# A change to a kernel

A Trainium2 kernel in raw Bass for eight cores. Each change is traced through the code before it is run; then its result is given, and at the end why.

## The inputs

From the reference program:

~~~python
D_MODEL = 1024
BATCH = 4
SEQ = 4096
DEPTH = 1
N_META = 16
MIX_WIDTH = D_MODEL
ATTN_WIDTH = MIX_WIDTH // 2
POOL_WIDTH = MIX_WIDTH - ATTN_WIDTH
ATTN_HEADS = 4
ATTN_VDIM = ATTN_WIDTH // ATTN_HEADS
ATTN_QKDIM = ATTN_VDIM // 2
POOL_WINDOWS = (2, 4, 8, 16)
POOL_GROUPS = len(POOL_WINDOWS)
POOL_GDIM = POOL_WIDTH // POOL_GROUPS
N_EXPERTS = 16
EC_CAPACITY_FACTOR = 2
D_FF_EXPERT = 2816
Q_BLOCK = 128
EPS = 1e-6
IN_WIDTH = 4 * ATTN_HEADS * ATTN_QKDIM + ATTN_WIDTH + POOL_WIDTH
def setup_inputs(seed: int = 0) -> dict:
    key = jax.random.key(seed)
    ks = jax.random.split(key, 16)
    f32 = jnp.float32
    nrm = lambda k, s, sc: jax.random.normal(k, s, f32) * sc
    return {
        "x": jax.random.normal(ks[0], (BATCH, SEQ, D_MODEL), f32),
        "meta_tokens": nrm(ks[1], (N_META, D_MODEL), 1.0),
        "g_mix": 1.0 + nrm(ks[2], (DEPTH, D_MODEL), 0.02),
        "w_in": nrm(ks[3], (DEPTH, D_MODEL, IN_WIDTH), D_MODEL ** -0.5),
        "lam_vecs": nrm(ks[4], (DEPTH, 4, ATTN_QKDIM), 0.1),
        "subln_gain": 1.0 + nrm(ks[5], (DEPTH, ATTN_VDIM), 0.02),
        "pool_w": nrm(ks[6], (DEPTH, POOL_GROUPS, POOL_GDIM, POOL_GDIM), POOL_GDIM ** -0.5),
        "pool_scale": 1.0 + nrm(ks[7], (DEPTH, POOL_WIDTH), 0.02),
        "w_o": nrm(ks[8], (DEPTH, MIX_WIDTH, D_MODEL), MIX_WIDTH ** -0.5),
        "g_ffn": 1.0 + nrm(ks[9], (DEPTH, D_MODEL), 0.02),
        "router_w": nrm(ks[10], (DEPTH, D_MODEL, N_EXPERTS), D_MODEL ** -0.5),
        "w_gate": nrm(ks[11], (DEPTH, N_EXPERTS, D_MODEL, D_FF_EXPERT), D_MODEL ** -0.5),
        "w_up": nrm(ks[12], (DEPTH, N_EXPERTS, D_MODEL, D_FF_EXPERT), D_MODEL ** -0.5),
        "w_down": nrm(ks[13], (DEPTH, N_EXPERTS, D_FF_EXPERT, D_MODEL), D_FF_EXPERT ** -0.5),
        "g_final": 1.0 + nrm(ks[14], (D_MODEL,), 0.02),
    }
~~~

## The kernel

This version passes the check below. Parts that the changes do not touch are left out, as marked.

~~~python
from contextlib import ExitStack
import math
import numpy as np
import ml_dtypes
import concourse.bass as bass
import concourse.mybir as mybir
from concourse.bass_utils import run_bass_kernel_spmd
F32 = mybir.dt.float32
BF16 = mybir.dt.bfloat16
I32 = mybir.dt.int32
ALU = mybir.AluOpType
AF = mybir.ActivationFunctionType
AX = mybir.AxisListType
D = 1024
L = 4112
NT = 33
LP = NT * 128
NE = 16
CAP = 514
FF = 2816
NF = FF // 128
NP = NF // 2
EPS = 1e-6
LAM_INIT = 0.2
SLOT_TILES = [(2, 128), (130, 128), (258, 128), (386, 128), (0, 2)]
NBLK = 33
RING, NSTG = 14, 6
TOTAL = NE * NBLK
STEPS = 88
BISECT_ITERS = 26
WINDOWS = (2, 4, 8, 16)
CH = 384
NCH = LP // CH
QB = 3
HORD = (3, 0, 2, 1)
NPT, NTMP = 7, 4
class Eng:
    def __init__(self, nc, e):
        self.nc = nc
        self.e = e
        self.passed = {}
    def wait_ge(self, sem, v):
        if v > self.passed.get(sem.num, 0):
            self.passed[sem.num] = v
            self.e.wait_ge(sem, v)
class Sems:
    def __init__(self, nc):
        self.nc = nc
        self.by = {}
    def __getitem__(self, name):
        if name not in self.by:
            self.by[name] = self.nc.alloc_semaphore(name="s_" + name)
        return self.by[name]
def slope(h):
    return 2.0 ** (-2.0 * (h + 1))
def proj_units():
    order, at = [], {}
# ... lines 58 to 66 left out
        at[u] = (k, by, n[by])
# ... lines 68 to 70 left out
    before, after = [], []
    for kb in range(NT):
# ... lines 73 to 81 left out
TILE_STEPS = ([(0, "aT"), (1, "aE")] + [(3 + i, "w%d" % i) for i in range(4)] + [(7 + i, "w%d" % (4 + i)) for i in range(4)]
              + [(8, "h0"), (12, "h1"), (13, "sq"), (14, "n2"), (17, "t0"), (18, "t1"), (19, "e0"), (20, "e1"),
                 (21, "l0"), (22, "l1"), (24, "mx"), (25, "ex"), (26, "sm")])
TILE_SLOTS = 27
def attn_schedule():
    pairs, phases, order_s, order_e, chunk_slots = [], [], [], [], []
    for c in range(NCH):
        first = len(order_s)
        for h in HORD:
            ph = attn_phases(c, h)
            outer = []
            for i, items in enumerate(ph):
                P = len(phases)
# ... lines 95 to 165 left out
def block_casts():
    at, due, n = [], {}, {"castA": 0, "castD": 0}
    for b in range(RING):
        n["castA"] += 1
        at.append(("castA", n["castA"]))
    b = RING
    for step in range(NE * STEPS):
        if b < TOTAL and block_last_step(b - RING) < step:
            eng = "castD" if b % 2 else "castA"
            n[eng] += 1
            at.append((eng, n[eng]))
            due[(eng, step)] = b
            b += 1
    assert b == TOTAL
    return at, due
def build():
    nc = bass.Bass("TRN2", target_bir_lowering=False)
    S = Sems(nc)
    def din(name, shape, dt=F32):
        return nc.dram_tensor(name, list(shape), dt, kind="ExternalInput").ap()
    hx = din("hx", [LP, D])
# ... lines 187 to 213 left out
    out = nc.dram_tensor("out", [4096, D], F32, kind="ExternalOutput").ap()
    accs = [nc.dram_tensor(f"acc{i}", [LP, 512], F32, kind="Internal").ap() for i in range(2)]
    n2d = nc.dram_tensor("n2d", [LP, D], BF16, kind="Internal").ap()
    pTd = nc.dram_tensor("pTd", [512, LP], BF16, kind="Internal").ap()
    pTd_v = pTd.rearrange("(g p) t -> p g t", p=128)
    w_in_v = w_in.rearrange("(c p) n -> p c n", p=128)
    w_o_v = w_o.rearrange("(c p) n -> p c n", p=128)
    p_order, p_at = proj_units()
    pairs, phases, order_s, order_e, slots_ = attn_schedule()
    s_at = {p: i for i, p in enumerate(order_s)}
    e_at = {p: i for i, p in enumerate(order_e)}
    d_at = {}
    for p in order_s:
        if pairs[p]["kind"] == "d":
            d_at[p] = len(d_at)
    d_of = {i: p for p, i in d_at.items()}
    unit_phase = [i for i, ph in enumerate(phases) if ph["end"]]
    cast_at, cast_due = block_casts()
    def m_free(u):
        i = m_at[u]
        if i == 0:
            return None
        kind, k = m_uses[i - 1]
        if kind == "q":
            return S["qt"], k + 1
        if kind == "sq":
            return S["tl"], k + 1
        if kind == "wo":
            return S["h1a"], k + 1
        if kind == "tr":
            return S["n2c%d" % (k % 2)], k // 2 + 1
        return S["lge"], k + 1
    with ExitStack() as g_:
        def sb(name, shape, dt=F32, es=g_):
            return es.enter_context(nc.sbuf_tensor("sb_" + name, list(shape), dt))
        def ps(name, shape, dt=F32, es=g_):
            return es.enter_context(nc.psum_tensor("ps_" + name, list(shape), dt))
# ... lines 251 to 268 left out
        P = ps("P", [128, 8, 512])
# ... lines 270 to 277 left out
        with s1:
            KT = sb("KT", [128, 4, LP], BF16, s1)
            QT = sb("QT", [128, 4, LP], BF16, s1)
            Vx = sb("Vx", [128, NT * 520], BF16, s1)
            V = Vx[:].rearrange("p (j h d) -> p j h d", j=NT, h=4)
# ... lines 283 to 285 left out
            with ExitStack() as sa:
# ... lines 287 to 291 left out
                UB = [sb(f"UB{i}", [128, 400], F32, sa) for i in range(6)]
                tA = sb("tA", [128, 400], F32, sa)
                tB = sb("tB", [128, 400], F32, sa)
                tC = sb("tC", [128, 384], F32, sa)
                pooled = [sb(f"pooled{i}", [128, CH], BF16, sa) for i in range(4)]
                pTc = [sb(f"pTc{i}", [128, 4, CH + 8], BF16, sa) for i in range(2)]
                nT = [sb(f"nT{i}", [128, 8, CH], BF16, sa) for i in range(2)]
                xt = [sb(f"xt{i}", [128, D], F32, sa) for i in range(2)]
                nt = [sb(f"nt{i}", [128, D], BF16, sa) for i in range(2)]
                ssqA = sb("ssqA", [128, NT], F32, sa)
                rstdA = sb("rstdA", [128, NT], F32, sa)
            with ExitStack() as sq_:
                PT = [sb(f"PT{i}", [128, 2, CH], BF16, sq_) for i in range(NPT)]
                tmp = [sb(f"tmp{i}", [128, 2, CH], F32, sq_) for i in range(NTMP)]
                acc = [sb(f"acc{i}", [128, 2, 387], F32, sq_) for i in range(2)]
                fill = sb("fill", [128, 768], F32, sq_)
                rden = sb("rden", [128, 2, QB], F32, sq_)
                tdif = sb("tdif", [128, QB, 128], F32, sq_)
                dif = sb("dif", [128, QB, 128], F32, sq_)
                ssqD = sb("ssqD", [128, QB], F32, sq_)
                rstdD = sb("rstdD", [128, QB], F32, sq_)
                aB = [sb(f"aB{i}", [128, QB, 512], BF16, sq_) for i in range(2)]
                aT = sb("aT", [128, 4, 128], BF16, sq_)
                wo = sb("wo", [128, 8, D], BF16, sq_)
                stgB = [sb(f"stgB{i}", [128, 2048], F32, sq_) for i in range(2)]
                xr = sb("xr", [128, D], F32, sq_)
                pTt = [sb(f"pTt{i}", [128, 4, 128], BF16, sq_) for i in range(2)]
                h1t = sb("h1t", [128, D], F32, sq_)
                n2f = sb("n2f", [128, D], F32, sq_)
                n2b = sb("n2b", [128, D], BF16, sq_)
                n2T = sb("n2T", [128, 8, 128], F32, sq_)
                ssq2 = sb("ssq2", [128, 1], F32, sq_)
                rstd2 = sb("rstd2", [128, 1], F32, sq_)
                lg = sb("lg", [128, NE], F32, sq_)
                mx = sb("mx", [128, 1], F32, sq_)
                se = sb("se", [128, 1], F32, sq_)
        SC = [P[:, 0:2, :], P[:, 2:4, :]]
        OA = P[:, 4:6, :]
        M0, M1 = P[:, 6, :], P[:, 7, :]
        early_loads = [(identb, identb_d), (gmix, gmix_rep_d)]
        const_loads = [(pw_f, pool_w.rearrange("g c d -> c g d")), (lam_rep, lam_rep_d), (corr, corr_d), (pscale_col, pscale_col_d),
                       (vones, vones_d), (astrip, astrip_d), (kbias, kbias_d), (qexp, qexp_d), (subln, subln_rep_d), (identf, identf_d),
                       (onesf, onesf_d), (ltri, ltri_d), (iota_s, iota_d), (toka, toka_d), (tokb, tokb_d), (validm, validm_d),
                       (vm1, vm1_d), (gffn_col, gffn_col_d), (rw_f, router_w.rearrange("(c p) n -> p c n", p=128))]
        NCONST = 16 * len(const_loads)
# ... lines 337 to 344 left out
        B = [P[:, i, :] for i in range(8)]
# ... lines 346 to 351 left out
        OH = [sb(f"OH{i}", [128, 3, 128], BF16) for i in range(4)]
# ... lines 353 to 363 left out
        NFB = 2 * NSTG
# ... lines 365 to 369 left out
        EV = {"act": "evA", "dve": "evD"}
        NEVA = max(n for (k, by, n) in p_at.values() if by == "act")
        NEVD = max(n for (k, by, n) in p_at.values() if by == "dve")
        PRJ = NCH * 15
        def xbank(ex, k):
            return B[(6 * ex + k) % 8]
        def cast_done(E, b):
            sem, n = cast_at[b]
            E.wait_ge(S[sem], n)
        def block_free(E, b):
            ex, i = divmod(b, NBLK)
            if i < 22:
                sem = "ud" if (i % 4 >= 2 if i < 20 else i == 21) else "gd"
                E.wait_ge(S[sem], 44 * ex + (8 * (i // 4) + 8 if i < 20 else 44))
            elif i < 32:
                E.wait_ge(S["wd"], 10 * ex + i - 21)
            else:
                E.wait_ge(S["dn"], 10 * (ex + 1))
        def cast_block(E, e, b, copy):
            E.wait_ge(S["d_w%d" % (b % NSTG)], 16 * (b // NSTG + 1))
            if b >= RING:
                block_free(E, b - RING)
            copy(Wr[b % RING][:], stg[b % NSTG][:]).then_inc(S[cast_at[b][0]], 1)
        def tokens_end(E):
            E.wait_ge(S["aff"], NT)
            E.wait_ge(S["lge"], NT)
            E.wait_ge(S["lgd"], NT)
            E.wait_ge(S["d_h1s"], 32 * NT)
            E.wait_ge(S["d_n2"], 16 * NT)
        def first_pass_end(E):
            E.wait_ge(S["prj"], PRJ)
            E.wait_ge(S["poolmm"], 4 * NCH)
            E.wait_ge(S["evA"], NEVA)
            E.wait_ge(S["evD"], NEVD)
            E.wait_ge(S["pooled"], 4 * NCH)
        def score_free(E, t):
            if t >= 2:
                p = order_s[t - 2]
                if p in d_at:
                    E.wait_ge(S["bi"], d_at[p] + 1)
                else:
                    E.wait_ge(S["ex"], e_at[p] + 1)
        def sync_program(e):
            E = Eng(nc, e)
            def load_x(g):
                if g >= 2:
                    E.wait_ge(S["nt"], g - 1)
                e.dma_start(out=xt[g % 2][:], in_=hx[g * 128:(g + 1) * 128, :]).then_inc(S["d_xt%d" % (g % 2)], 16)
            def pool_rows_out(c):
                t0 = max(0, c * CH - 8)
                o0 = t0 - (c * CH - 8)
                n = CH + 8 if c == NCH - 1 else CH
                E.wait_ge(S["evA"], p_at[(c, "P", 3)][2])
                E.wait_ge(S["pz"], 9)
                e.dma_start(out=pTd_v[:, :, t0:t0 + n - o0], in_=pTc[c % 2][:, :, o0:n]).then_inc(S["d_ps%d" % (c % 2)], 16)
# ... lines 425 to 440 left out
                    pool_rows_out(c - 1)
            pool_rows_out(NCH - 1)
            first_pass_end(E)
            for i in range(4):
                if i >= 2:
                    E.wait_ge(S["wo"], i - 1)
                e.dma_start(out=stgB[i % 2][:].rearrange("p (c n) -> p c n", c=8), in_=w_o_v[:, :, 256 * i:256 * (i + 1)]).then_inc(S["d_wo%d" % (i % 2)], 16)
            for sl in slots_:
                for g, what in sl["tile"]:
                    if what == "aT":
                        if g:
                            E.wait_ge(S["h1a"], 2 * g)
                        e.dma_start(out=xr[:], in_=hx[g * 128:(g + 1) * 128, :]).then_inc(S["d_xr"], 16)
                        if g == 0:
                            E.wait_ge(S["d_ps0"], 16 * 6)
                            E.wait_ge(S["d_ps1"], 16 * 5)
                        if g >= 2:
                            E.wait_ge(S["wod"], 2 * (g - 1))
                        e.dma_start(out=pTt[g % 2][:], in_=pTd_v[:, :, g * 128:(g + 1) * 128]).then_inc(S["d_pT%d" % (g % 2)], 16)
                    elif what == "h1":
                        E.wait_ge(S["h1a"], 2 * g + 2)
                        for half in range(2):
                            e.dma_start(out=accs[half][g * 128:(g + 1) * 128, :],
                                        in_=h1t[:, half * 512:(half + 1) * 512]).then_inc(S["d_h1s"], 16)
                    elif what == "n2":
                        E.wait_ge(S["n2b"], g + 1)
                        e.dma_start(out=n2d[g * 128:(g + 1) * 128, :], in_=n2b[:]).then_inc(S["d_n2"], 16)
            tokens_end(E)
            e.dma_start(out=gfin[:], in_=gfin_rep_d).then_inc(S["d_gf"], 16)
# ... lines 470 to 493 left out
            def load_h(j):
                if j >= NFB:
                    E.wait_ge(S["d_of%d" % (j % NFB)], 16 * (j // NFB))
                for half in range(2):
                    e.dma_start(out=fb[j % NFB][:, half * 512:(half + 1) * 512],
                                in_=accs[half][j * 128:(j + 1) * 128, :]).then_inc(S["d_hf%d" % (j % NFB)], 16)
# ... lines 500 to 510 left out
        def pool_program(e):
            E = Eng(nc, e)
            roots = [0]
            def root(to, frm, eps, done):
                n = frm.shape[1]
                e.tensor_scalar(out=to, in0=frm, scalar1=eps, scalar2=None, op0=ALU.add).then_inc(S["rt0"], 1)
                roots[0] += 1
                E.wait_ge(S["rt0"], roots[0])
                e.tensor_tensor(out=to, in0=to, in1=mhalf[:, 0:n], op=ALU.pow).then_inc(done, 1)
            def rows_scale(g):
                E.wait_ge(S["sqA"], g + 1)
                root(rstdA[:, g:g + 1], ssqA[:, g:g + 1], D * EPS, S["rsA"])
            e.memset(epsc[:], EPS).then_inc(S["pz"], 1)
            e.memset(mhalf[:], -0.5).then_inc(S["pz"], 1)
            for i in range(6):
                e.memset(UB[i][:], 0.0).then_inc(S["pz"], 1)
            e.memset(pTc[0][:, :, CH:CH + 8], 0.0).then_inc(S["pz"], 1)
            E.wait_ge(S["pz"], 9)
            for g in range(3):
                rows_scale(g)
            E.wait_ge(S["d_const"], NCONST)
            E.wait_ge(S["wcA"], 4)
            E.wait_ge(S["wcD"], 4)
            for h in range(4):
                e.tensor_copy(out=V[:, :, h, 128], in_=vones[:]).then_inc(S["vo"], 1)
            for g in range(3, NT):
                rows_scale(g)
            first_pass_end(E)
            scales = []
            for t, sl in enumerate(slots_):
                if scales and scales[0][0] <= t:
                    u = scales.pop(0)[1]
                    E.wait_ge(S["po"], 11 * u + 9)
                    E.wait_ge(S["ab"], u)
                    root(rstdD[:], ssqD[:], 128 * EPS, S["rsD"])
                scales += [(t + 3, unit_phase.index(k)) for k in sl["end"] if phases[k]["end"]]
                for g, what in sl["tile"]:
                    if what == "sq":
                        E.wait_ge(S["sq2"], g + 1)
                        if g:
                            E.wait_ge(S["n2f"], g)
                        root(rstd2[:], ssq2[:], D * EPS, S["rs2"])
                    elif what == "n2":
                        E.wait_ge(S["n2f"], g + 1)
                        if g:
                            E.wait_ge(S["d_n2"], 16 * g)
                        e.tensor_copy(out=n2b[:], in_=n2f[:]).then_inc(S["n2b"], 1)
            tokens_end(E)
            e.memset(xg[:], 0.0).then_inc(S["mz"], 1)
            e.memset(hidT[:], 0.0).then_inc(S["mz"], 1)
            E.wait_ge(S["mz"], 2)
            def gather(ex):
                E.wait_ge(S["idx"], ex + 1)
                for st, (s0, ns) in enumerate(SLOT_TILES):
                    if ex:
                        E.wait_ge(S["tr3"], (ex - 1) * 5 + st + 1)
                    e.indirect_dma_start(
                        out=xg[0:ns, st, :], out_offset=None, in_=n2d,
                        in_offset=bass.IndirectOffsetOnAxis(ap=idxi[ex % 3][0:ns, st:st + 1], axis=0),
                    ).then_inc(S["d_g%d" % st], 16)
# ... lines 571 to 588 left out
        def tensor_program(e):
            E = Eng(nc, e)
            E.wait_ge(S["d_early"], 32)
            def norm_transposes(g):
                bt = (M0, M1)[g % 2].bitcast(BF16).rearrange("p (c n) -> p c n", c=8)
                E.wait_ge(S["nt"], g + 1)
                if g >= 2:
                    E.wait_ge(S["nT"], g - 1)
                for cc in range(8):
                    i = e.transpose(out=bt[:, cc, :], in_=nt[g % 2][:, cc * 128:(cc + 1) * 128], identity=identb[:])
                i.then_inc(S["tr"], 1)
            def unit_bank(u):
                k = p_at[u][0]
                if k >= 6:
                    _, by, n = p_at[p_order[k - 6]]
                    E.wait_ge(S[EV[by]], n)
                return P[:, k % 6, :]
            def pool_products(c):
                for gi in range(4):
                    to = unit_bank((c, "P", gi))
                    E.wait_ge(S["pooled"], 4 * c + gi + 1)
                    e.matmul(to[:, 0:CH], lhsT=pw_b[:, gi, :], rhs=pooled[gi][:], start=True, stop=True).then_inc(S["poolmm"], 1)
            for g in range(QB):
                norm_transposes(g)
# ... lines 613 to 658 left out
            def tile_step(g, what):
# ... lines 660 to 668 left out
                elif what[0] == "w":
                    k = int(what[1])
                    half, q = divmod(k, 4)
                    if k == 0:
                        E.wait_ge(S["aTe"], g + 1)
                        E.wait_ge(S["wo"], 4)
                        if g:
                            E.wait_ge(S["lge"], g)
# ... lines 677 to 683 left out
                elif what[0] == "t":
                    hb = int(what[1])
                    E.wait_ge(S["n2f"], g + 1)
                    E.wait_ge(S["h1a"], 2 * g + 1 + hb)
                    pv = (M1, M0)[hb].rearrange("p (c n) -> p c n", c=4)
                    for cc in range(4):
                        i = e.transpose(out=pv[:, cc, :], in_=n2f[:, (hb * 4 + cc) * 128:(hb * 4 + cc + 1) * 128], identity=identf[:])
                    i.then_inc(S["tr2"], 1)
                elif what[0] == "l":
                    hb = int(what[1])
                    E.wait_ge(S["n2c"], 2 * g + 1 + hb)
                    for cc in range(4 * hb, 4 * hb + 4):
                        i = e.matmul(M1[:, 0:NE], lhsT=n2T[:, cc, :], rhs=rw_g[:, cc, :], start=cc == 0, stop=cc == 7)
                    if hb:
                        i.then_inc(S["lgd"], 1)
            for t, sl in enumerate(slots_):
                if sl["S"] is not None:
                    p = pairs[sl["S"]]
                    q = slice(p["c"] * CH + 128 * p["qa"], p["c"] * CH + 128 * (p["qa"] + p["qn"]))
                    score_free(E, t)
                    for m in range(2):
                        i = e.matmul(SC[t % 2][:, m, 128 * p["qa"]:128 * (p["qa"] + p["qn"])], lhsT=KT[64 * m:64 * m + 64, p["h"], p["kb"] * 128:(p["kb"] + 1) * 128],
                                     rhs=QT[64 * m:64 * m + 64, p["h"], q], start=True, stop=True)
                    i.then_inc(S["sc"], 1)
                for a in sl["AV"]:
                    p = pairs[order_e[a]]
                    E.wait_ge(S["ex"], a + 1)
                    if p["first"] and p["phase"]:
                        E.wait_ge(S["ev"], p["phase"])
                    for m in range(2):
                        for b in range(p["qa"], p["qa"] + p["qn"]):
                            i = e.matmul(OA[:, m, 129 * b:129 * b + 129], lhsT=PT[a % NPT][:, m, 128 * b:128 * (b + 1)], rhs=V[:, p["kb"], p["h"], 0:129],
                                         start=p["first"] and b == p["qa"], stop=p["last"], skip_group_check=True)
                    i.then_inc(S["avd"], 1)
                for g, what in sl["tile"]:
                    tile_step(g, what)
            tokens_end(E)
            for it in range(BISECT_ITERS):
                E.wait_ge(S["cnt"], it + 1)
                e.matmul(B[0][:, 0:NE], lhsT=onesf[:], rhs=cntp[:], start=True, stop=True).then_inc(S["cntmm"], 1)
            E.wait_ge(S["cnt"], BISECT_ITERS + 1)
            e.matmul(B[0][:, 0:NE], lhsT=ltri[:], rhs=cntp[:], start=True, stop=True).then_inc(S["cntmm"], 1)
            E.wait_ge(S["mz"], 2)
            def slots(ex, k, to):
                K = 11 * ex + k
                E.wait_ge(S["bld"], K + 1)
                for jj in range(3):
                    j = 3 * k + jj
                    i = e.matmul(to[:, 0:25], lhsT=OH[K % 4][:, jj, :], rhs=R5[ex % 2][:, j, :, :].rearrange("p a v -> p (a v)"),
                                 start=j == 0, stop=j == NT - 1)
                i.then_inc(S["cmm"], 1)
            def rows_transposed(ex, st, to):
                bt = to[:].bitcast(BF16).rearrange("p (c n) -> p c n", c=8)
                E.wait_ge(S["d_g%d" % st], 16 * (ex + 1))
                if st:
                    E.wait_ge(S["xgT"], 5 * ex + st)
                for cc in range(8):
                    i = e.transpose(out=bt[:, cc, :], in_=xg[:, st, cc * 128:(cc + 1) * 128], identity=identb[:, :])
                i.then_inc(S["tr3"], 1)
# ... lines 743 to 817 left out
        def vector_program(e):
            E = Eng(nc, e)
            def norm(g):
                E.wait_ge(S["sqA"], g + 1)
                E.wait_ge(S["d_xt%d" % (g % 2)], 16 * (g // 2 + 1))
                E.wait_ge(S["rsA"], g + 1)
                if g >= 2:
                    E.wait_ge(S["tr"], g - 1)
                e.scalar_tensor_tensor(out=nt[g % 2][:], in0=xt[g % 2][:], scalar=rstdA[:, g:g + 1], in1=gmix[:], op0=ALU.mult, op1=ALU.mult).then_inc(S["nt"], 1)
            def window_sums(c, gi, n):
                w = WINDOWS[gi]
# ... lines 829 to 856 left out
                if c in (0, NCH - 1):
                    cs = slice(8, 16) if c == 0 else slice(L - 8 - (c * CH - 8), L - (c * CH - 8))
                    e.tensor_tensor(out=tC[:, cs], in0=tC[:, cs], in1=corr[:, gi, 0 if c == 0 else 8:8 if c == 0 else 16], op=ALU.mult).then_inc(S["win"], 1)
                    n += 1
                    E.wait_ge(S["win"], n)
                if c:
                    E.wait_ge(S["poolmm"], 4 * (c - 1) + gi + 1)
                e.scalar_tensor_tensor(out=pooled[gi][:], in0=tC[:], scalar=1.0 / w, in1=ug[:, 8:392], op0=ALU.mult, op1=ALU.subtract).then_inc(S["pooled"], 1)
                return n
            wcasts = [wkq[:, :, 0, :, 0, :], wkq[:, :, 0, :, 1, :], wvu[:, :, 512:768], wvu[:, :, 768:1024],
                      wkq[:, :, 1, :, 0, :], wkq[:, :, 1, :, 1, :], wvu[:, :, 0:256], wvu[:, :, 256:512]]
            def weight(i):
                E.wait_ge(S["d_ws%d" % (i % 4)], 16 * (i // 4 + 1))
                src = stgA[i % 4].rearrange("p (c n) -> p c n", c=8)
                if i in (0, 4):
                    src = stgA[i % 4].rearrange("p (c h d) -> p c h d", c=8, h=4)
                e.tensor_copy(out=wcasts[i], in_=src).then_inc(S["wcD"], 1)
            E.wait_ge(S["d_early"], 32)
            e.tensor_scalar(out=gmix[:], in0=gmix[:], scalar1=32.0, scalar2=None, op0=ALU.mult).then_inc(S["gm"], 1)
            E.wait_ge(S["gm"], 1)
            norm(0)
# ... lines 878 to 882 left out
            lam4 = lam_rep.rearrange("p (i w k) -> p i w k", i=2, w=2)
            e.tensor_tensor(out=lamt[:], in0=lam4[:, :, 0, :], in1=lam4[:, :, 1, :], op=ALU.mult).then_inc(S["lam"], 1)
            E.wait_ge(S["lam"], 1)
            e.tensor_reduce(out=lam2[:], in_=lamt[:], axis=AX.X, op=ALU.add).then_inc(S["lam"], 1)
# ... lines 887 to 892 left out
            e.tensor_scalar(out=neglam[:], in0=neglam[:], scalar1=-LAM_INIT, scalar2=None, op0=ALU.add).then_inc(S["lam"], 1)
            e.tensor_scalar(out=subln[:], in0=subln[:], scalar1=(1.0 - LAM_INIT) * math.sqrt(128.0), scalar2=None, op0=ALU.mult).then_inc(S["lam"], 1)
            for cc in range(8):
                e.tensor_scalar(out=rw_g[:, cc, :], in0=rw_f[:, cc, :], scalar1=gffn_col[:, cc:cc + 1], scalar2=None, op0=ALU.mult).then_inc(S["rwg"], 1)
            nwin = 0
            E.wait_ge(S["pz"], 9)
            for c in range(NCH):
# ... lines 900 to 902 left out
                for gi in range(4):
# ... lines 904 to 912 left out
                    E.wait_ge(S["prj"], 15 * c + 4 + gi + 1)
                    e.tensor_copy(out=UB[k % 6][:, 16:400], in_=P[:, bk % 6, 0:CH]).then_inc(S["evD"], 1)
                if c + 1 < NCH:
                    norm(3 * c + 5)
# ... lines 917 to 923 left out
            def phase_end(k):
                ph = phases[k]
                u = sum(1 for x in unit_phase if x < k)
                A = acc[u % 2]
# ... lines 928 to 957 left out
            def unit_step(u, k):
# ... lines 959 to 961 left out
                if k == 0:
# ... lines 963 to 965 left out
                    E.wait_ge(S["po"], n + 1)
                    e.tensor_scalar(out=rden[:, 1, :], in0=rden[:, 1, :], scalar1=neglam[:], scalar2=None, op0=ALU.mult).then_inc(S["po"], 1)
                    E.wait_ge(S["po"], n + 2)
                    e.tensor_tensor(out=tdif[:], in0=A4[:, 1, :, 0:128], in1=rden[:, 1, :].unsqueeze(2).to_broadcast([128, QB, 128]), op=ALU.mult).then_inc(S["po"], 1)
                elif k == 1:
                    E.wait_ge(S["po"], n + 3)
                    for b in range(QB):
                        e.scalar_tensor_tensor(out=dif[:, b, :], in0=A4[:, 0, b, 0:128], scalar=rden[:, 0, b:b + 1], in1=tdif[:, b, :],
                                               op0=ALU.mult, op1=ALU.add).then_inc(S["po"], 1)
                elif k == 2:
                    E.wait_ge(S["po"], n + 6)
                    for b in range(QB):
                        e.scalar_tensor_tensor(out=tdif[:, b, :], in0=dif[:, b, :], scalar=1.0, in1=dif[:, b, :], op0=ALU.mult, op1=ALU.mult,
                                               accum_out=ssqD[:, b:b + 1]).then_inc(S["po"], 1)
                else:
                    E.wait_ge(S["rsD"], u + 1)
# ... lines 982 to 988 left out
                        else:
                            i.then_inc(S["ab"], 1)
            def tile_step(g, what):
                if what == "aE":
                    E.wait_ge(S["aTd"], g + 1)
                    if g:
                        E.wait_ge(S["wod"], 2 * g)
                    e.tensor_copy(out=aT[:], in_=M0.bitcast(BF16).rearrange("p (c n) -> p c n", c=8)[:, 0:4, :]).then_inc(S["aTe"], 1)
                elif what[0] == "h":
                    half = int(what[1])
                    E.wait_ge(S["d_xr"], 16 * (g + 1))
                    E.wait_ge(S["wod"], 2 * g + half + 1)
                    if g:
                        E.wait_ge(S["d_h1s"], 32 * g)
                        E.wait_ge(S["n2f"], g)
                    e.tensor_tensor(out=h1t[:, half * 512:(half + 1) * 512], in0=(M1, M0)[half], in1=xr[:, half * 512:(half + 1) * 512], op=ALU.add).then_inc(S["h1a"], 1)
                elif what == "sq":
                    E.wait_ge(S["h1a"], 2 * g + 2)
                    if g:
                        E.wait_ge(S["tr2"], 2 * g)
                        E.wait_ge(S["n2b"], g)
                    e.scalar_tensor_tensor(out=n2f[:], in0=h1t[:], scalar=1.0, in1=h1t[:], op0=ALU.mult, op1=ALU.mult, accum_out=ssq2[:]).then_inc(S["sq2"], 1)
                elif what == "n2":
                    E.wait_ge(S["rs2"], g + 1)
                    e.tensor_scalar(out=n2f[:], in0=h1t[:], scalar1=rstd2[:], scalar2=32.0, op0=ALU.mult, op1=ALU.mult).then_inc(S["n2f"], 1)
                elif what[0] == "e" and what != "ex":
                    hb = int(what[1])
                    E.wait_ge(S["tr2"], 2 * g + hb + 1)
                    if g:
                        E.wait_ge(S["lgd"], g)
                    e.tensor_copy(out=n2T[:, 4 * hb:4 * hb + 4, :], in_=(M1, M0)[hb].rearrange("p (c n) -> p c n", c=4)).then_inc(S["n2c"], 1)
                elif what == "mx":
                    E.wait_ge(S["lgd"], g + 1)
                    if g:
                        E.wait_ge(S["lge"], g)
                    e.tensor_reduce(out=mx[:], in_=M1[:, 0:NE], axis=AX.X, op=ALU.max).then_inc(S["mx"], 1)
                    E.wait_ge(S["mx"], 2 * g + 1)
                    e.tensor_scalar(out=mx[:], in0=mx[:], scalar1=-1.0, scalar2=None, op0=ALU.mult).then_inc(S["mx"], 1)
                elif what == "sm":
                    E.wait_ge(S["lge"], g + 1)
                    e.reciprocal(out=se[:], in_=se[:]).then_inc(S["sm"], 1)
                    E.wait_ge(S["sm"], 2 * g + 1)
                    e.tensor_scalar(out=lg[:], in0=lg[:], scalar1=se[:], scalar2=None, op0=ALU.mult).then_inc(S["sm"], 1)
                    E.wait_ge(S["sm"], 2 * g + 2)
                    e.scalar_tensor_tensor(out=aff_all[:, g, :], in0=lg[:], scalar=validm[:, g:g + 1], in1=vm1[:, g:g + 1].to_broadcast([128, NE]),
                                           op0=ALU.mult, op1=ALU.add).then_inc(S["aff"], 1)
            later = []
            wide = False
            for t, sl in enumerate(slots_):
                if sl["S"] is not None and sl["S"] in d_at:
                    p = pairs[sl["S"]]
                    k = d_at[sl["S"]]
                    j = p["kb"] - 3 * p["c"]
                    E.wait_ge(S["sc"], t + 1)
                    if k >= NTMP:
                        E.wait_ge(S["ex"], e_at[d_of[k - NTMP]] + 1)
                    e.scalar_tensor_tensor(out=tmp[k % NTMP][:], in0=astrip[:, 256 - 128 * j:256 - 128 * j + CH].unsqueeze(1).to_broadcast([128, 2, CH]),
                                           scalar=slope(p["h"]), in1=SC[t % 2][:, :, 0:CH], op0=ALU.mult, op1=ALU.add).then_inc(S["bi"], 1)
                for k in sl["end"]:
                    phase_end(k)
# ... lines 1049 to 1057 left out
                if t in (2, 4, 6, 8):
# ... lines 1059 to 1061 left out
                    E.wait_ge(S["d_wo%d" % (i % 2)], 16 * (i // 2 + 1))
                    e.tensor_copy(out=wo[:, :, 256 * i:256 * (i + 1)], in_=stgB[i % 2][:].rearrange("p (c n) -> p c n", c=8)).then_inc(S["wo"], 1)
                for g, what in sl["tile"]:
                    tile_step(g, what)
# ... lines 1066 to 1069 left out
            for it in range(BISECT_ITERS):
# ... lines 1071 to 1076 left out
                E.wait_ge(S["cntmm"], it + 1)
                e.tensor_scalar(out=gsel[:], in0=B[0][:, 0:NE], scalar1=CAP - 0.5, scalar2=step, op0=ALU.is_ge, op1=ALU.mult).then_inc(S["rt"], 1)
                E.wait_ge(S["rt"], lo_n + 2)
                e.tensor_tensor(out=lo[:], in0=lo[:], in1=gsel[:], op=ALU.add).then_inc(S["rt"], 1)
# ... lines 1081 to 1087 left out
            for ex in range(NE):
                e.tensor_tensor_scan(out=pos[:, ex, :], data0=onesc[:], data1=msk[:, ex, :], initial=0.0, op0=ALU.mult, op1=ALU.add).then_inc(S["rt"], 1)
            E.wait_ge(S["rt"], lo_n + 2 + NE)
            e.scalar_tensor_tensor(out=pos[:], in0=msk[:], scalar=-1001.0, in1=pos[:], op0=ALU.mult, op1=ALU.add).then_inc(S["rt"], 1)
            E.wait_ge(S["rt"], lo_n + 3 + NE)
            e.tensor_tensor(out=pos[:], in0=pos[:], in1=basep[:].unsqueeze(2).to_broadcast([128, NE, NT]), op=ALU.add).then_inc(S["rt"], 1)
# ... lines 1094 to 1110 left out
            def slot_places(ex):
                n = 2 + 13 * ex + 5
                pe = pos[:, ex, :]
                E.wait_ge(S["vp"], n)
                e.tensor_scalar(out=pb5[:], in0=pe, scalar1=128.0, scalar2=None, op0=ALU.is_ge).then_inc(S["vp"], 1)
                for i in range(2, 6):
                    E.wait_ge(S["vp"], n + i - 1)
                    e.scalar_tensor_tensor(out=pb5[:], in0=pe, scalar=128.0 * i, in1=pb5[:], op0=ALU.is_ge, op1=ALU.add).then_inc(S["vp"], 1)
                E.wait_ge(S["vp"], n + 5)
                if ex:
                    E.wait_ge(S["bld"], 11 * ex)
                e.scalar_tensor_tensor(out=pa[:], in0=pb5[:], scalar=-128.0, in1=pe, op0=ALU.mult, op1=ALU.add).then_inc(S["vp"], 1)
            def slot_values(ex):
                n = 2 + 13 * ex + 11
                E.wait_ge(S["vp"], n)
                e.tensor_tensor(out=eqb[:], in0=iota_s[:, 0:5].unsqueeze(1).to_broadcast([128, NT, 5]),
                                in1=pb5[:].unsqueeze(2).to_broadcast([128, NT, 5]), op=ALU.is_equal).then_inc(S["vp"], 1)
                E.wait_ge(S["vp"], n + 1)
                if ex >= 2:
                    E.wait_ge(S["cmm"], 11 * (ex - 1))
                e.tensor_tensor(out=R5[ex % 2][:], in0=eqb[:].unsqueeze(3).to_broadcast([128, NT, 5, 5]),
                                in1=vals[:].unsqueeze(2).to_broadcast([128, NT, 5, 5]), op=ALU.mult).then_inc(S["vp"], 1)
            def slot_rows(ex, k):
                K = 11 * ex + k
                E.wait_ge(S["vp"], 2 + 13 * ex + 13)
                if K >= 4:
                    E.wait_ge(S["cmm"], K - 3)
                e.tensor_tensor(out=OH[K % 4][:], in0=iota_s[:].unsqueeze(1).to_broadcast([128, 3, 128]),
                                in1=pa[:, 3 * k:3 * k + 3].unsqueeze(2).to_broadcast([128, 3, 128]), op=ALU.is_equal).then_inc(S["bld"], 1)
            def rows_and_gates(ex, frm):
# ... lines 1141 to 1145 left out
                E.wait_ge(S["idxv"], ex + 1)
                e.scalar_tensor_tensor(out=idxf[:], in0=idxv[:, :, 0], scalar=64.0, in1=idxv[:, :, 1], op0=ALU.mult, op1=ALU.add).then_inc(S["gt"], 1)
                E.wait_ge(S["gt"], 3 * ex + 1)
                if ex >= 3:
# ... lines 1150 to 1156 left out
            def rows_in(ex, st, frm):
                s0, ns = SLOT_TILES[st]
                bt = frm[:].bitcast(BF16).rearrange("p (c n) -> p c n", c=8)
                E.wait_ge(S["tr3"], ex * 5 + st + 1)
                if ex >= 2:
                    E.wait_ge(S["ud"], 44 * (ex - 1))
                e.tensor_tensor(out=xgT[ex % 2][:, :, s0:s0 + ns], in0=bt[:, :, 0:ns], in1=gffn_col[:, :].unsqueeze(2).to_broadcast([128, 8, ns]), op=ALU.mult).then_inc(S["xgT"], 1)
            def rows_out(ex, half):
                for st in (0, 2, 4):
                    s0, ns = SLOT_TILES[st]
                    E.wait_ge(S["dn"], 10 * ex + 5 * half + st + 1)
                    if ex:
                        E.wait_ge(S["d_s%d_%d" % (st, half)], 16 * ex)
                    e.tensor_scalar(out=yt[5 * half + st][0:ns, :], in0=xbank(ex, 4 + 5 * half + st)[0:ns, 0:512], scalar1=gat[ex % 3][0:ns, st:st + 1], scalar2=None,
                                    op0=ALU.mult).then_inc(S["yvD"], 1)
            def weights(ex, step):
                b = cast_due.get(("castD", ex * STEPS + step))
                if b is not None:
                    cast_block(E, e, b, lambda o, i: e.tensor_copy(out=o, in_=i))
# ... lines 1176 to 1216 left out
        def scalar_program(e):
            E = Eng(nc, e)
            def square(g):
                E.wait_ge(S["d_xt%d" % (g % 2)], 16 * (g // 2 + 1))
                if g >= 2:
                    E.wait_ge(S["tr"], g - 1)
                e.activation(out=nt[g % 2][:], in_=xt[g % 2][:], func=AF.Square, accum_out=ssqA[:, g:g + 1]).then_inc(S["sqA"], 1)
            def norm_rows_in(g):
                c = g // QB
                E.wait_ge(S["tr"], g + 1)
                if c >= 2:
                    E.wait_ge(S["prj"], 15 * (c - 1))
                e.activation(out=nT[c % 2][:, :, (g % QB) * 128:(g % QB + 1) * 128], in_=(M0, M1)[g % 2].bitcast(BF16).rearrange("p (c n) -> p c n", c=8),
                             func=AF.Copy).then_inc(S["nT"], 1)
            def weight(i):
                E.wait_ge(S["d_ws%d" % (i % 4)], 16 * (i // 4 + 1))
                src = stgA[i % 4].rearrange("p (c n) -> p c n", c=8)
                dst = wvu[:, :, 768:1024] if i == 3 else wvu[:, :, 256:512]
                if i in (1, 5):
                    src = stgA[i % 4].rearrange("p (c h d) -> p c h d", c=8, h=4)
                    dst = wkq[:, :, i // 4, :, 1, :]
                e.activation(out=dst, in_=src, func=AF.Copy).then_inc(S["wcA"], 1)
            def pool_out(c):
                for gi in range(4):
                    k, by, n = p_at[(c, "P", gi)]
                    E.wait_ge(S["poolmm"], 4 * c + gi + 1)
                    if c >= 2:
                        E.wait_ge(S["d_ps%d" % (c % 2)], 16 * (c // 2))
                    e.activation(out=pTc[c % 2][:, gi, 0:CH], in_=P[:, k % 6, 0:CH], func=AF.Copy, scale=pscale_col[:, gi:gi + 1]).then_inc(S["evA"], 1)
# ... lines 1246 to 1322 left out
            def convert(b):
                cast_block(E, e, b, lambda o, i: e.activation(out=o, in_=i, func=AF.Copy))
            def rows_out(ex, half):
                E.wait_ge(S["gt"], 3 * (ex + 1))
                for st in (1, 3):
                    s0, ns = SLOT_TILES[st]
                    E.wait_ge(S["dn"], 10 * ex + 5 * half + st + 1)
                    if ex:
                        E.wait_ge(S["d_s%d_%d" % (st, half)], 16 * ex)
                    e.activation(out=yt[5 * half + st][:], in_=xbank(ex, 4 + 5 * half + st)[:, 0:512], func=AF.Copy, scale=gat[ex % 3][:, st:st + 1]).then_inc(S["yvA"], 1)
            def weights(ex, step):
                b = cast_due.get(("castA", ex * STEPS + step))
                if b is not None:
                    convert(b)
# ... lines 1337 to 1362 left out
            def _(e):
                tensor_program(e)
            @block.vector
            def _(e):
                vector_program(e)
            @block.scalar
            def _(e):
                scalar_program(e)
            @block.gpsimd
            def _(e):
                pool_program(e)
            @block.sync
            def _(e):
                sync_program(e)
# ... lines 1377 to 1386 left out
    kb = np.zeros((128, 4, 2, 31), np.float32)
# ... lines 1388 to 1416 left out
_NC_CACHE = {}
def _get_nc():
    if 0 not in _NC_CACHE:
        _NC_CACHE[0] = build()
    return _NC_CACHE[0]
# ... lines 1422 to 1441 left out
    for core in range(8):
        b = core // 2
        hx = np.zeros((LP, D), np.float32)
# ... lines 1445 to 1450 left out
def kernel(x, meta_tokens, g_mix, w_in, lam_vecs, subln_gain, pool_w, pool_scale, w_o,
           g_ffn, router_w, w_gate, w_up, w_down, g_final):
    in_maps = _prep_inputs(x, meta_tokens, g_mix, w_in, lam_vecs, subln_gain, pool_w, pool_scale, w_o,
                           g_ffn, router_w, w_gate, w_up, w_down, g_final)
    nc = _get_nc()
    res = run_bass_kernel_spmd(nc, in_maps, core_ids=list(range(8)))
    outs = [np.asarray(res.results[2 * b]["out"], dtype=np.float32) for b in range(4)]
    return np.stack(outs, axis=0)
~~~

## The check

Each version is built for the chip and then run in the instruction-level simulator with its race detector on. The run must end, and the outputs must be finite and agree with the reference within bounds. A version can fail by a data race, a semaphore race, a deadlock, NaN or inf, wrong values, a read of memory that it has not written, or a refusal by the build. The simulator fills memory that was never written with NaN and refuses most reads of bytes that still belong to an earlier tile.

## Change 1, to the kernel above

~~~diff
--- before.py
+++ after.py
@@ -227,6 +227,7 @@
         if pairs[p]["kind"] == "d":
             d_at[p] = len(d_at)
     d_of = {i: p for p, i in d_at.items()}
+    chunk_end = [max(i for i, p in enumerate(order_s) if pairs[p]["c"] == c) + 1 for c in range(NCH)]
     unit_phase = [i for i, ph in enumerate(phases) if ph["end"]]
     cast_at, cast_due = block_casts()
     def m_free(u):
@@ -304,7 +305,7 @@
                 PT = [sb(f"PT{i}", [128, 2, CH], BF16, sq_) for i in range(NPT)]
                 tmp = [sb(f"tmp{i}", [128, 2, CH], F32, sq_) for i in range(NTMP)]
                 acc = [sb(f"acc{i}", [128, 2, 387], F32, sq_) for i in range(2)]
-                fill = sb("fill", [128, 768], F32, sq_)
+                QZ = [sb(f"QZ{i}", [128, 4, 2, CH], BF16, sq_) for i in range(2)]
                 rden = sb("rden", [128, 2, QB], F32, sq_)
                 tdif = sb("tdif", [128, QB, 128], F32, sq_)
                 dif = sb("dif", [128, QB, 128], F32, sq_)
@@ -314,12 +315,10 @@
                 aT = sb("aT", [128, 4, 128], BF16, sq_)
                 wo = sb("wo", [128, 8, D], BF16, sq_)
                 stgB = [sb(f"stgB{i}", [128, 2048], F32, sq_) for i in range(2)]
-                xr = sb("xr", [128, D], F32, sq_)
+                xr, h1t, n2f = stgB[0][:, 0:D], stgB[0][:, D:2 * D], stgB[1][:, 0:D]
+                n2T = stgB[1][:, D:2 * D].rearrange("p (c n) -> p c n", c=8)
                 pTt = [sb(f"pTt{i}", [128, 4, 128], BF16, sq_) for i in range(2)]
-                h1t = sb("h1t", [128, D], F32, sq_)
-                n2f = sb("n2f", [128, D], F32, sq_)
                 n2b = sb("n2b", [128, D], BF16, sq_)
-                n2T = sb("n2T", [128, 8, 128], F32, sq_)
                 ssq2 = sb("ssq2", [128, 1], F32, sq_)
                 rstd2 = sb("rstd2", [128, 1], F32, sq_)
                 lg = sb("lg", [128, NE], F32, sq_)
@@ -450,7 +449,8 @@
                     if what == "aT":
                         if g:
                             E.wait_ge(S["h1a"], 2 * g)
-                        e.dma_start(out=xr[:], in_=hx[g * 128:(g + 1) * 128, :]).then_inc(S["d_xr"], 16)
+                        E.wait_ge(S["wo"], 4)
+                        e.dma_start(out=xr, in_=hx[g * 128:(g + 1) * 128, :]).then_inc(S["d_xr"], 16)
                         if g == 0:
                             E.wait_ge(S["d_ps0"], 16 * 6)
                             E.wait_ge(S["d_ps1"], 16 * 5)
@@ -536,8 +536,22 @@
             for g in range(3, NT):
                 rows_scale(g)
             first_pass_end(E)
+            for i in range(2):
+                e.memset(QZ[i][:], 0.0).then_inc(S["qz0"], 1)
+            E.wait_ge(S["qz0"], 2)
+            def queries(c):
+                if c >= 2:
+                    E.wait_ge(S["sc"], chunk_end[c - 2])
+                for m in range(2):
+                    rows = slice(64 * m, 64 * m + 64)
+                    e.tensor_copy(out=QZ[c % 2][rows, :, m, :], in_=QT[rows, :, c * CH:(c + 1) * CH]).then_inc(S["qz"], 1)
+                    E.wait_ge(S["qz"], 2 * c + m + 1)
+            queries(0)
+            queries(1)
             scales = []
             for t, sl in enumerate(slots_):
+                if t + 1 in chunk_end[0:NCH - 2]:
+                    queries(chunk_end.index(t + 1) + 2)
                 if scales and scales[0][0] <= t:
                     u = scales.pop(0)[1]
                     E.wait_ge(S["po"], 11 * u + 9)
@@ -554,7 +568,7 @@
                         E.wait_ge(S["n2f"], g + 1)
                         if g:
                             E.wait_ge(S["d_n2"], 16 * g)
-                        e.tensor_copy(out=n2b[:], in_=n2f[:]).then_inc(S["n2b"], 1)
+                        e.tensor_copy(out=n2b[:], in_=n2f).then_inc(S["n2b"], 1)
             tokens_end(E)
             e.memset(xg[:], 0.0).then_inc(S["mz"], 1)
             e.memset(hidT[:], 0.0).then_inc(S["mz"], 1)
@@ -699,11 +713,12 @@
             for t, sl in enumerate(slots_):
                 if sl["S"] is not None:
                     p = pairs[sl["S"]]
-                    q = slice(p["c"] * CH + 128 * p["qa"], p["c"] * CH + 128 * (p["qa"] + p["qn"]))
+                    q = slice(128 * p["qa"], 128 * (p["qa"] + p["qn"]))
                     score_free(E, t)
+                    E.wait_ge(S["qz"], 2 * (p["c"] + 1))
                     for m in range(2):
-                        i = e.matmul(SC[t % 2][:, m, 128 * p["qa"]:128 * (p["qa"] + p["qn"])], lhsT=KT[64 * m:64 * m + 64, p["h"], p["kb"] * 128:(p["kb"] + 1) * 128],
-                                     rhs=QT[64 * m:64 * m + 64, p["h"], q], start=True, stop=True)
+                        i = e.matmul(SC[t % 2][:, m, q], lhsT=KT[:, p["h"], p["kb"] * 128:(p["kb"] + 1) * 128],
+                                     rhs=QZ[p["c"] % 2][:, p["h"], m, q], start=True, stop=True)
                     i.then_inc(S["sc"], 1)
                 for a in sl["AV"]:
                     p = pairs[order_e[a]]
@@ -998,6 +1013,7 @@
                     half = int(what[1])
                     E.wait_ge(S["d_xr"], 16 * (g + 1))
                     E.wait_ge(S["wod"], 2 * g + half + 1)
+                    E.wait_ge(S["wo"], 4)
                     if g:
                         E.wait_ge(S["d_h1s"], 32 * g)
                         E.wait_ge(S["n2f"], g)
@@ -1007,10 +1023,10 @@
                     if g:
                         E.wait_ge(S["tr2"], 2 * g)
                         E.wait_ge(S["n2b"], g)
-                    e.scalar_tensor_tensor(out=n2f[:], in0=h1t[:], scalar=1.0, in1=h1t[:], op0=ALU.mult, op1=ALU.mult, accum_out=ssq2[:]).then_inc(S["sq2"], 1)
+                    e.scalar_tensor_tensor(out=n2f, in0=h1t, scalar=1.0, in1=h1t, op0=ALU.mult, op1=ALU.mult, accum_out=ssq2[:]).then_inc(S["sq2"], 1)
                 elif what == "n2":
                     E.wait_ge(S["rs2"], g + 1)
-                    e.tensor_scalar(out=n2f[:], in0=h1t[:], scalar1=rstd2[:], scalar2=32.0, op0=ALU.mult, op1=ALU.mult).then_inc(S["n2f"], 1)
+                    e.tensor_scalar(out=n2f, in0=h1t, scalar1=rstd2[:], scalar2=32.0, op0=ALU.mult, op1=ALU.mult).then_inc(S["n2f"], 1)
                 elif what[0] == "e" and what != "ex":
                     hb = int(what[1])
                     E.wait_ge(S["tr2"], 2 * g + hb + 1)
~~~

### Trace

1. The hunks, in order.
   - `chunk_end`: host list, one entry per chunk (NCH = 11), from `order_s` and `pairs`.
   - `fill` (3072 bytes per partition) goes; `QZ[0..1]`, [128,4,2,384] bf16, 6144 bytes each, arrive.
   - `xr`, `h1t` become the halves of `stgB[0]`; `n2f`, `n2T` the halves of `stgB[1]`.
   - Sync waits `wo` ≥ 4 before the `xr` load.
   - Pool zeroes `QZ` (`qz0`), then `queries(c)` fills it from `QT` (`qz`); `queries(0)`, `queries(1)` come first, the others inside the slot loop.
   - `n2b` copy: spelling only.
   - PE scores: wait `qz`, lhsT is all 128 rows of `KT`, rhs is `QZ`, output `SC[t % 2][:, m, q]`.
   - DVE "h": a wait `wo` ≥ 4. "sq" and "n2": spelling only.

2. Space: +12288 − 3072 − 16384 = −7168 bytes, so `sq_` shrinks. No use of `fill` is printed; the left-out lines cannot be checked for one.

3. Do the shifted addresses in `sq_` meet something of `sa` still in use? `PT` 10752, `tmp` 12288 and `acc` 6192 put `QZ` at about 29232..41520 relative to the start; then `rden`, `tdif`, `dif` and the two statistics reach about 44640, `aB` about 50784, `aT` about 51808, `wo` about 68192, `stgB` about 84576. In `sa`, lines 287 to 291 are left out, but `wkq` and `wvu` must hold 2048 columns × 8 × 2 = 32768 bytes. If they precede `UB`, then `UB` is at 32768, `pooled` at 47104, `pTc` at 50176..56448 or later. `QZ` thus meets weights and `UB`. Pool runs `first_pass_end(E)` before the memsets: `prj` covers the weight readers, and `pooled` ≥ 44 the window sums reading `UB`. `first_pass_end` does not cover the DMA that reads `pTc`, but on this layout `QZ` stops below it. The new `stgB` starts above `pTc`, on `nT`, `xt`, `nt` and the statistics, all consumed before the last `prj`.

4. `wo` lies over `pTc` on this layout, as did the old one at about 42592..58976. Its first cast is in the branch whose lines 1059 to 1061 are left out, so the wait on `d_ps` cannot be checked. The only newly placed writers there are `aB[1]` and `aT`. `aT` is written in "aE", after `aTd`, in a token tile that follows a finished chunk. How `aB` is chosen lies in left-out lines; at [128, QB, 512] each holds one chunk's four heads, and DVE writes it in its later unit steps, while the casts are at t = 2 to 8. No unordered pair follows from the printed lines.

5. `QZ` contents. Memsets cover every byte, and `E.wait_ge(S["qz0"], 2)` comes before the copies. That wait is needed: the Trainium skill's GPSIMD page says consecutive Pool instructions are no barrier between cores. For m = 0 the copy takes rows 0..63, source and target both [64,4,384]; for m = 1 rows 64..127. The opposite 64 rows of each m stay zero for good, since later copies write the same halves. Pool copying SBUF to SBUF from partition 64 is legal. `QT` is ready: `evA` ≥ NEVA and `evD` ≥ NEVD are in `first_pass_end`.

6. Score product. K grows from 64 to 128; the added rows multiply `KT` of the other map by zero. The old code read both halves of `KT`, so these rows are written, and zero times finite is zero. Output columns, `q` = 128·qa .. 128·(qa+qn), equal the old ones; m still selects the bank, N ≤ 384 fp32 fits 2 KiB. Values stay the same.

7. Is `qz` counted right? `queries(0)` brings 1, 2; `queries(1)` 3, 4; `queries(c)` ends at 2c+2. PE waits 2(c+1). Pool alone increments it and waits after each copy, so no other increment can satisfy a wait. The last: `chunk_end[0:9]` gives index 8, hence `queries(10)` and 22, the value chunk 10 needs.

8. Is a `QZ` buffer overwritten while read? `queries(2)` waits `sc` ≥ `chunk_end[0]`. `score_free` uses `order_s[t - 2]` at slot t and DVE waits `sc` ≥ t+1, so slot t carries score t. With `chunk_end` the maximum index plus one, all chunk 0 scores are finished. `sc` sits on the second matmul, and the tensor page states that matmuls complete in program order. Closed, for every c.

9. Could Pool's new wait deadlock? At slot t = `chunk_end[c]` − 1 Pool waits for PE's score of the same slot before its own work there. That score is PE's first item in slot t; it needs `bi` or `ex` of score t−2, and PE's earlier slots. Pool has already done its items of slots below t. DVE's `bi` for t−2 precedes any item of slot t, so printed consumers of Pool's slot-t root ("n2", one step after "sq" in `TILE_STEPS`) lie later. `attn_schedule` is partly left out, but `first = len(order_s)` per chunk points to chunks in order. PE needs `queries(c+2)` only after the whole of chunk c+1, a long lead. Slot 0 needs only `queries(0)`, which waits on no score.

10. `stgB` reuse. DMAs i = 2, 3 wait `wo` ≥ 1, 2. DVE's casts at t = 2, 4, 6, 8 take `wo` to 4, each after its own `d_wo`. Sync then waits `wo` ≥ 4 before `xr`, so neither a load nor a cast touches `stgB[0]` any more. DVE waits `wo` ≥ 4 before `h1t`; its `n2f` and `n2T` writes follow, with the same wait behind them. This covers `stgB[1]` too.

11. Can the `wo` waits hang? The four `wo` loads are issued before sync's slot loop, and the casts precede DVE's `tile_step` calls in a slot. PE's "w0" already needs `wo` ≥ 4 and DVE's "h0" needs its `wod`, so "h0" could never precede the last cast. No cycle.

12. Later rounds: `xr` waits `h1a` 2g; `h1t` waits `d_h1s` 32g and `n2f` g; `n2f` waits `tr2` 2g and `n2b` g; `n2T` waits `lgd` g. The four views are disjoint. Views are 1024 columns, and `n2T` splits as 8 × 128, so shapes hold, including PE's `n2T[:, cc, :]`.

13. After the phase, Pool's `xg` and `hidT` memsets follow `tokens_end`; `lgd` ≥ NT closes PE's earlier score reads of `QZ`.

14. Weighing: no fault was found in printed lines. The riskiest new access is the overwrite of `QZ[c % 2]` two chunks on, closed by `E.wait_ge(S["sc"], chunk_end[c - 2])`; next is the `xr` load into `stgB[0]`, closed by `E.wait_ge(S["wo"], 4)`. What remains is layout and schedule in left-out lines. The forecast is a pass.

Verdict before the run: it passes the check (chance of passing: 86 in 100).

### Result

The version passed the check. It also gave the right result on a Trainium2 chip.

## Why change 1 passed

A near version failed with a data race:

~~~text
RaceCondition: Serialization hazard (Pool instruction with Q7 core 0 reading SBUF partitions 64-79 then Pool instruction with Q7 core 4 reading SBUF partitions 64-79): the earlier instruction is Pool instruction #89 and engine Pool is only synchronized with Pool instructions through #87 when the current instruction issues; two Q7 cores both reading, or both writing, the same 16 SBUF partitions at the same time can corrupt data and hang the Pool engine (seen on trn2 hardware). Make the Pool engine wait for the earlier instruction's completion before it issues the current one.
Earlier instruction:
[cut]
~~~

From that version to this one:

~~~diff
--- before.py
+++ after.py
@@ -546,4 +546,5 @@
                     rows = slice(64 * m, 64 * m + 64)
                     e.tensor_copy(out=QZ[c % 2][rows, :, m, :], in_=QT[rows, :, c * CH:(c + 1) * CH]).then_inc(S["qz"], 1)
+                    E.wait_ge(S["qz"], 2 * c + m + 1)
             queries(0)
             queries(1)
~~~

The place where this could most easily have broken is the m = 1 copy in `queries`. A Pool compute instruction counts its Q7 cores from the operand's start partition. The copy of rows 64 to 127 therefore puts core 0 on partitions 64-79, while a full-width Pool instruction puts core 4 there. The message states the rule: two cores reading, or both writing, the same 16 partitions at once can corrupt data and hang the engine, as seen on trn2.

The near version lacked only `E.wait_ge(S["qz"], 2 * c + m + 1)`. Its message names core 0 reading 64-79 in Pool instruction #89, then core 4 reading the same rows, with Pool synchronized only through #87. The first is an m = 1 copy. The second is likely a full-width instruction such as the `tensor_scalar` in `root` or the `n2b` copy, but the cut message does not name it.

With the wait, Pool issues nothing after an m = 1 copy until that copy has completed. The wait after m = 0 likewise stands between earlier full-width work and the m = 1 copy, and the `qz0` wait separates the full-width memsets from the copies.

Reuse of `QZ[c % 2]` is held by `E.wait_ge(S["sc"], chunk_end[c - 2])`, and the `stgB` views by `E.wait_ge(S["wo"], 4)`.

The trace in hindsight. Steps 8 and 10 decided the forecast by closing the reuse of `QZ` and of `stgB`. The real risk was only half reached: step 5 cites the missing barrier between Pool cores for the `qz0` wait, and step 7 notes that Pool "waits after each copy", but uses that only to count `qz`. No step maps cores to partitions for the copy that starts at 64. Steps 2, 3, 4 and 9 rested partly on left-out lines, for other uses of `fill`, the layout before `UB`, the `d_ps` order and the schedule. The pass settles those doubts for the simulator, and the chip run gave the right result.

To carry over. When a change adds Pool compute instructions that start at a partition other than 0, map their Q7 cores from that start, and check that a completion wait separates them from neighbouring Pool instructions whose different cores touch the same 16 partitions.
